# Block combining mLSTM, latent attention and gated output projections

A Trainium2 kernel in Tile, and a series of changes to it. Each change is traced through the code, then its result is given.

The kernel transposes and splits the input into high and low F32R halves (`hT`), and every projection is a three-matmul product `mm3` that accumulates in "acc" PSUM tiles over K while weights stream through the "raw", "whi" and "wlo" slots. A latent-attention branch runs over eight pairs of heads and an mLSTM branch over eight heads, and each stores its gated result in DRAM tiles that are later reloaded for `w_b` and `w_a`. The Scalar engine does the activations and many of the copies, the Vector and GpSimd engines do the elementwise work and the Vector engine the other copies, the Tensor engine does the matmuls and transposes, and the Sync queue issues the DMAs. Working tiles rotate through 24 "big" slots, 5 "tmp" slots and 8 PSUM banks, five for "acc" and three for "aux". All ordering between engines comes from the framework, which tracks each tile's readers and writers, emits the semaphores and frees a slot only after its last accessor.

## The inputs

The reference program's inputs, by name, type and shape:

~~~text
x: float32 [1, 512, 2048]
positions: int32 [1, 512]
norm_g: float32 [1, 2048]
w_in: float32 [1, 2048, 15440]
gate_bias: float32 [1, 16]
conv_w: float32 [1, 4, 2048]
mlstm_norm_g: float32 [1, 2048]
w_a: float32 [1, 2048, 2048]
q_lat_g: float32 [1, 512]
kv_lat_g: float32 [1, 512]
w_uq: float32 [1, 512, 3072]
w_ukv: float32 [1, 512, 4096]
q_norm_g: float32 [1, 192]
k_norm_g: float32 [1, 192]
w_b: float32 [1, 2048, 2048]
w_out: float32 [1, 2048, 2048]
~~~

## The kernel

This version passes the check below.

~~~python
import math
from contextlib import ExitStack
import numpy as np
import concourse.bass as bass
import concourse.tile as tile
from concourse import mybir
from concourse._compat import with_exitstack
F32 = mybir.dt.float32
F32R = mybir.dt.float32r
BF16 = mybir.dt.bfloat16
I32 = mybir.dt.int32
AF = mybir.ActivationFunctionType
ALU = mybir.AluOpType
AX = mybir.AxisListType
P = 128
S = 512
T = S // P
D = 2048
KD = D // P
EPS = 1e-6
MASKED = -1e30
H_A, DK_A, DV_A = 8, 128, 256
H_B, DN, DR, DVB = 16, 128, 64, 128
DHQ = DN + DR
LORA = 512
KL = LORA // P
OFF_QA, OFF_KA, OFF_VA, OFF_OA, OFF_IF, OFF_ZA = 0, 1024, 2048, 4096, 6144, 6160
OFF_C, OFF_ZB, OFF_GA, OFF_GB = 8208, 9296, 11344, 13392
NB_RAW, NB_W, NB_L, NB_BIG, NB_T, NB_ACC, NB_AUX = 4, 3, 2, 24, 5, 5, 3
@with_exitstack
def hybrid_kernel(
    ctx: ExitStack,
    tc: tile.TileContext,
    x, positions, norm_g, w_in, gate_bias, conv_w, mlstm_norm_g, w_a,
    q_lat_g, kv_lat_g, w_uq, w_ukv, q_norm_g, k_norm_g, w_b, w_out,
    ident_c, tri_c, mask_c, freq_c,
    out,
    probe=None,
):
    nc = tc.nc
    V, A, G, PE, SP = nc.vector, nc.scalar, nc.gpsimd, nc.tensor, nc.sync
    cst = ctx.enter_context(tc.tile_pool(name="cst", bufs=1))
    hp = ctx.enter_context(tc.tile_pool(name="hp", bufs=1))
    wp = ctx.enter_context(tc.tile_pool(name="wp", bufs=1))
    bp = ctx.enter_context(tc.tile_pool(name="bp", bufs=NB_BIG))
    tp = ctx.enter_context(tc.tile_pool(name="tp", bufs=NB_T))
    sp = ctx.enter_context(tc.tile_pool(name="sp", bufs=4))
    pa = ctx.enter_context(tc.tile_pool(name="pa", bufs=NB_ACC, space=bass.MemoryType.PSUM))
    pb = ctx.enter_context(tc.tile_pool(name="pb", bufs=NB_AUX, space=bass.MemoryType.PSUM))
    dp = ctx.enter_context(tc.tile_pool(name="dp", bufs=1, space=bass.MemoryType.DRAM))
    uid = [0]
    def nm(s):
        uid[0] += 1
        return f"{s}_{uid[0]}"
    def const(shape, dt, name):
        return cst.tile(shape, dt, tag=name, name=name)
    def big(shape, dt, name):
        return bp.tile(shape, dt, tag="big", name=nm(name))
    def tmp(n, name, dt=F32):
        return tp.tile([P, 516], dt, tag="tmp", name=nm(name))[:, :n]
    def small(shape, name, bufs=None):
        return sp.tile(shape, F32, tag=name, name=nm(name), bufs=bufs)
    def acc():
        return pa.tile([P, 512], F32, tag="acc", name=nm("acc"))
    def aux():
        return pb.tile([P, 512], F32, tag="aux", name=nm("aux"))
    def f32(ap):
        return ap.bitcast(F32)
    def split(dst_hi, dst_lo, src):
        A.copy(dst_hi, src)
        V.tensor_tensor(dst_lo, src, f32(dst_hi), ALU.subtract)
    def split_scaled(dst_hi, dst_lo, src, scale):
        A.activation(dst_hi, src, AF.Copy, scale=scale)
        V.scalar_tensor_tensor(dst_lo, src, scale, f32(dst_hi), ALU.mult, ALU.subtract)
    def mm3(ps, lh, ll, rh, rl, start, stop):
        PE.matmul(ps, lh, rh, start=start, stop=False)
        PE.matmul(ps, lh, rl, start=False, stop=False)
        PE.matmul(ps, ll, rh, start=False, stop=stop)
    def rsqrt(dst, a, n):
        y = small([P, n], "rs_y")
        t = small([P, n], "rs_t")
        G.tensor_tensor(y, a, mhalf[:, :n], ALU.pow)
        G.tensor_tensor(t, a, y, ALU.mult)
        G.tensor_tensor(t, t, y, ALU.mult)
        G.tensor_scalar(t, t, -0.5, 1.5, ALU.mult, ALU.add)
        G.tensor_tensor(dst, t, y, ALU.mult)
    def load_w(src, col, width, kn):
        per = max(1, 512 // width)
        hi = lo = None
        for k in range(kn):
            if k % per == 0:
                raw = wp.tile([P, per, width], F32, tag="raw", name=nm("raw"), bufs=NB_RAW)
                SP.dma_start(
                    raw,
                    src[k * P:(k + per) * P, col:col + width].rearrange("(r p) c -> p r c", p=P),
                )
                hi = wp.tile([P, per, width], F32R, tag="whi", name=nm("whi"), bufs=NB_W)
                lo = wp.tile([P, per, width], F32R, tag="wlo", name=nm("wlo"), bufs=NB_L)
                split(hi, lo, raw)
            yield hi[:, k % per, :], lo[:, k % per, :]
    def proj_tok(weights, width, lhs, kn, evac):
        ps = [acc() for _ in range(T)]
        for k, (wh, wl) in enumerate(weights):
            lh, ll = lhs(k)
            for t in range(T):
                mm3(ps[t][:, :width], lh[:, t * P:(t + 1) * P], ll[:, t * P:(t + 1) * P], wh, wl,
                    k == 0, k == kn - 1)
        for t in range(T):
            evac(t, ps[t][:, :width])
    def proj_ch(weights, nsub, rhs, kn, evac):
        ps = [acc() for _ in range(nsub)]
        for k, (wh, wl) in enumerate(weights):
            rh, rl = rhs(k)
            for s in range(nsub):
                mm3(ps[s], wh[:, s * P:(s + 1) * P], wl[:, s * P:(s + 1) * P], rh, rl,
                    k == 0, k == kn - 1)
        for s in range(nsub):
            evac(s, ps[s])
    ident = const([P, P], F32, "ident")
    SP.dma_start(ident, ident_c)
    ng = const([P, KD], F32, "ng")
    SP.dma_start(ng, norm_g.rearrange("o (k p) -> p (o k)", p=P))
    hT = {}
    ssx = const([P, KD, T], F32, "ssx")
    junk = const([P, 512], BF16, "junk")
    def make_h(k):
        xr = wp.tile([P, T, P], F32, tag="raw", name=nm("xr"), bufs=NB_RAW)
        SP.dma_start(xr, x[0, :, k * P:(k + 1) * P].rearrange("(t p) c -> p t c", p=P))
        ps = aux()
        for t in range(T):
            PE.transpose(ps[:, t * P:(t + 1) * P], xr[:, t, :], ident)
        hi = hp.tile([P, S], F32R, tag=f"hh{k}", name=nm("hh"))
        lo = hp.tile([P, S], F32R, tag=f"hl{k}", name=nm("hl"))
        split_scaled(hi, lo, ps, ng[:, k:k + 1])
        hT[k] = (hi, lo)
        sq = tmp(512, "sq")
        G.tensor_tensor(sq, xr.rearrange("p t c -> p (t c)"), xr.rearrange("p t c -> p (t c)"), ALU.mult)
        V.tensor_reduce(ssx[:, k, :], sq.rearrange("p (t c) -> p t c", t=T), AX.X, ALU.add)
    def get_h(k):
        if k not in hT:
            make_h(k)
        return hT[k]
    wg_raw = const([P, KD, 16], F32, "wg_raw")
    cq = [big([P, 2, 512], F32, "cq") for _ in range(2)]
    ckv = [big([P, 2, 512], F32, "ckv") for _ in range(2)]
    misc = const([P, T, 80], F32, "misc")
    def evac_c(g):
        def evac(t, ps):
            q, kv = cq[t // 2][:, t % 2, :], ckv[t // 2][:, t % 2, :]
            if g == 0:
                A.copy(q[:, 0:368], ps)
            elif g == 1:
                A.copy(q[:, 368:512], ps[:, 0:144])
                V.tensor_copy(kv[:, 0:224], ps[:, 144:368])
            else:
                A.copy(kv[:, 224:512], ps[:, 0:288])
                V.tensor_copy(misc[:, t, :], ps[:, 288:368])
        return evac
    def load_c2():
        for k in range(KD):
            raw = wp.tile([P, 352], F32, tag="raw", name=nm("raw"), bufs=NB_RAW)
            SP.dma_start(raw, w_in[k * P:(k + 1) * P, OFF_C + 736:OFF_C + 1088])
            hi = wp.tile([P, 368], F32R, tag="whi", name=nm("whi"), bufs=NB_W)
            lo = wp.tile([P, 368], F32R, tag="wlo", name=nm("wlo"), bufs=NB_L)
            split(hi[:, :352], lo[:, :352], raw)
            split(hi[:, 352:368], lo[:, 352:368], wg_raw[:, k, :])
            yield hi, lo
    proj_tok(load_w(w_in, OFF_C, 368, KD), 368, get_h, KD, evac_c(0))
    SP.dma_start(wg_raw, w_in[:, OFF_IF:OFF_IF + 16].rearrange("(k p) c -> p k c", p=P))
    mhalf = const([P, 32], F32, "mhalf")
    G.memset(mhalf, -0.5)
    ones = const([P, P], F32, "ones")
    G.memset(ones, 1.0)
    msx = const([P, T], F32, "msx")
    V.tensor_reduce(msx, ssx.rearrange("p j t -> p t j"), AX.X, ALU.add)
    V.tensor_scalar(msx, msx, 1.0 / D, EPS, ALU.mult, ALU.add)
    r = const([P, T], F32, "r")
    rsqrt(r, msx, T)
    r_half = const([P, T], F32, "r_half")
    V.tensor_scalar(r_half, r, 0.5, None, ALU.mult)
    rB = const([P, S], F32, "rB")
    ps_r = aux()
    for t in range(T):
        dg = tmp(P, "diag")
        V.tensor_scalar(dg, ident, r[:, t:t + 1], None, ALU.mult)
        PE.matmul(ps_r[:, t * P:(t + 1) * P], ones, dg, start=True, stop=True)
    A.copy(rB, ps_r)
    proj_tok(load_w(w_in, OFF_C + 368, 368, KD), 368, get_h, KD, evac_c(1))
    identb = const([P, P], BF16, "identb")
    V.tensor_copy(identb, ident)
    mask_f = tmp(P, "mask_f")
    SP.dma_start(mask_f, mask_c)
    maskb = const([P, P], BF16, "maskb")
    V.tensor_copy(maskb, mask_f)
    tri = const([P, P], F32, "tri")
    SP.dma_start(tri, tri_c)
    qlg = const([P, KL], F32, "qlg")
    SP.dma_start(qlg, q_lat_g.rearrange("o (k p) -> p (o k)", p=P))
    kvlg = const([P, KL], F32, "kvlg")
    SP.dma_start(kvlg, kv_lat_g.rearrange("o (k p) -> p (o k)", p=P))
    gqn = const([P, 1], F32, "gqn")
    SP.dma_start(gqn, q_norm_g[:, 0:DN].rearrange("o p -> p o"))
    gkn = const([P, 1], F32, "gkn")
    SP.dma_start(gkn, k_norm_g[:, 0:DN].rearrange("o p -> p o"))
    gqr = const([P, DR], F32, "gqr")
    SP.dma_start(gqr, q_norm_g[0:1, DN:DHQ].broadcast_to([P, DR]))
    gkr = const([P, DR], F32, "gkr")
    SP.dma_start(gkr, k_norm_g[0:1, DN:DHQ].broadcast_to([P, DR]))
    gbias = const([P, 16], F32, "gbias")
    SP.dma_start(gbias, gate_bias[0:1, :].broadcast_to([P, 16]))
    freq = const([P, 32], F32, "freq")
    SP.dma_start(freq, freq_c[0:1, :].broadcast_to([P, 32]))
    pos_i = const([P, T], I32, "pos_i")
    SP.dma_start(pos_i, positions.rearrange("o (t p) -> p (o t)", p=P))
    cw = const([P, KD, 4], F32, "cw")
    for j in range(4):
        SP.dma_start(cw[:, :, j], conv_w[0, j, :].rearrange("(k p) -> p k", p=P))
    mgh = const([P, KD], F32, "mgh")
    SP.dma_start(mgh, mlstm_norm_g.rearrange("o (k p) -> p (o k)", p=P))
    V.tensor_scalar(mgh, mgh, 0.5, None, ALU.mult)
    proj_tok(load_c2(), 368, get_h, KD, evac_c(2))
    pos_f = const([P, T], F32, "pos_f")
    V.tensor_copy(pos_f, pos_i)
    ropes = [tmp(512, "rope").rearrange("p (a n) -> p a n", a=4) for _ in range(2)]
    angf, jq, z2, sn = [ropes[0][:, a, :] for a in range(4)]
    cs, j4, qa = [ropes[1][:, a, :] for a in range(3)]
    ang = angf.rearrange("p (t f) -> p t f", t=T)
    for t in range(T):
        V.tensor_scalar(ang[:, t, :], freq, pos_f[:, t:t + 1], None, ALU.mult)
    MAGIC = 12582912.0
    V.tensor_scalar(jq, angf, float(np.float32(2.0 / math.pi)), MAGIC, ALU.mult, ALU.add)
    V.tensor_scalar(jq, jq, -MAGIC, None, ALU.add)
    rest = math.pi / 2
    parts = []
    for _ in range(4):
        m, e = math.frexp(rest)
        part = math.floor(m * 64) / 64 * 2.0 ** e
        parts.append(part)
        rest -= part
    parts.append(rest)
    for part in parts:
        V.scalar_tensor_tensor(angf, jq, -part, angf, ALU.mult, ALU.add)
    V.tensor_tensor(z2, angf, angf, ALU.mult)
    SC = [2.7557319e-06, -1.9841270e-04, 8.3333333e-03, -1.6666667e-01]
    CC = [-2.7557319e-07, 2.4801587e-05, -1.3888889e-03, 4.1666667e-02, -0.5]
    V.tensor_scalar(sn, z2, SC[0], None, ALU.mult)
    for c in SC[1:]:
        V.scalar_tensor_tensor(sn, sn, c, z2, ALU.add, ALU.mult)
    V.scalar_tensor_tensor(sn, sn, 1.0, angf, ALU.bypass, ALU.mult)
    V.tensor_tensor(sn, sn, angf, ALU.add)
    V.tensor_scalar(cs, z2, CC[0], None, ALU.mult)
    for c in CC[1:]:
        V.scalar_tensor_tensor(cs, cs, c, z2, ALU.add, ALU.mult)
    V.tensor_scalar(cs, cs, 1.0, None, ALU.add)
    V.tensor_scalar(j4, jq, 0.25, MAGIC, ALU.mult, ALU.add)
    V.tensor_scalar(j4, j4, -MAGIC, None, ALU.add)
    V.scalar_tensor_tensor(j4, j4, -4.0, jq, ALU.mult, ALU.add)
    V.tensor_tensor(qa, j4, j4, ALU.mult)
    V.tensor_scalar(qa, qa, -1.0, 1.0, ALU.mult, ALU.add)
    V.tensor_scalar(qa, qa, -1.0, None, ALU.max)
    qb = jq
    V.tensor_tensor(qb, qa, qa, ALU.mult)
    V.tensor_scalar(qb, qb, -1.0, 1.0, ALU.mult, ALU.add)
    V.tensor_tensor(qb, qb, j4, ALU.mult)
    sc_t = tmp(256, "sc_t").rearrange("p (a n) -> p a n", a=2)
    sinf, cosf = sc_t[:, 0], sc_t[:, 1]
    sin_t = sinf.rearrange("p (t f) -> p t f", t=T)
    cos_t = cosf.rearrange("p (t f) -> p t f", t=T)
    V.tensor_tensor(z2, sn, qb, ALU.mult)
    V.tensor_tensor(cosf, cs, qa, ALU.mult)
    V.tensor_tensor(cosf, cosf, z2, ALU.subtract)
    V.tensor_tensor(z2, cs, qb, ALU.mult)
    V.tensor_tensor(sinf, sn, qa, ALU.mult)
    V.tensor_tensor(sinf, sinf, z2, ALU.add)
    def rope_tables(g, tab):
        ta, tb = tab[:, 0], tab[:, 1]
        g1 = g[:, 0:32].unsqueeze(1).broadcast_to([P, T, 32])
        g2 = g[:, 32:64].unsqueeze(1).broadcast_to([P, T, 32])
        G.tensor_tensor(ta[:, :, 0:32], cos_t, g1, ALU.mult)
        G.tensor_tensor(ta[:, :, 32:64], cos_t, g2, ALU.mult)
        V.scalar_tensor_tensor(tb[:, :, 0:32], sin_t, -1.0, g2, ALU.mult, ALU.mult)
        G.tensor_tensor(tb[:, :, 32:64], sin_t, g1, ALU.mult)
        return ta, tb
    rqa, rqb = rope_tables(gqr, const([P, 2, T, DR], F32, "rq"))
    rka, rkb = rope_tables(gkr, tmp(512, "rk").rearrange("p (a t f) -> p a t f", a=2, t=T))
    krs2 = tmp(512, "kr").rearrange("p (a t f) -> p a t f", a=2, t=T)
    kr, krt = krs2[:, 0], krs2[:, 1]
    for t in range(T):
        V.tensor_scalar(kr[:, t, :], misc[:, t, 0:64], r[:, t:t + 1], None, ALU.mult)
    ssr = const([P, T], F32, "ssr")
    ssl = small([P, 2, T], "ssl", bufs=1)
    for t in range(T):
        A.activation(junk, cq[t // 2][:, t % 2, :], AF.Square, accum_out=ssl[:, 0, t:t + 1])
        A.activation(junk, ckv[t // 2][:, t % 2, :], AF.Square, accum_out=ssl[:, 1, t:t + 1])
        A.activation(junk[:, :DR], kr[:, t, :], AF.Square, accum_out=ssr[:, t:t + 1])
    msl = small([P, 2, T], "msl", bufs=1)
    V.tensor_scalar(ssl, ssl, 1.0 / LORA, None, ALU.mult)
    V.scalar_tensor_tensor(msl, msx.unsqueeze(1).broadcast_to([P, 2, T]), EPS, ssl, ALU.mult, ALU.add)
    scl = small([P, 2, T], "scl", bufs=1)
    rsqrt(scl.rearrange("p a t -> p (a t)"), msl.rearrange("p a t -> p (a t)"), 2 * T)
    latT = [[], []]
    for i, (c, gain) in enumerate(((cq, qlg), (ckv, kvlg))):
        for t in range(T):
            V.tensor_scalar(c[t // 2][:, t % 2, :], c[t // 2][:, t % 2, :], scl[:, i, t:t + 1], None, ALU.mult)
    for i, (c, gain) in enumerate(((cq, qlg), (ckv, kvlg))):
        for k in range(KL):
            ps = aux()
            for t in range(T):
                PE.transpose(ps[:, t * P:(t + 1) * P], c[t // 2][:, t % 2, k * P:(k + 1) * P], ident)
            lt = big([P, 2, S], F32R, "lat")
            split_scaled(lt[:, 0, :], lt[:, 1, :], ps, gain[:, k:k + 1])
            latT[i].append((lt[:, 0, :], lt[:, 1, :]))
    krope = const([P, T, DR], F32, "krope")
    G.tensor_tensor(krope, kr, rka, ALU.mult)
    G.tensor_tensor(krt[:, :, 0:32], kr[:, :, 32:64], rkb[:, :, 0:32], ALU.mult)
    G.tensor_tensor(krt[:, :, 32:64], kr[:, :, 0:32], rkb[:, :, 32:64], ALU.mult)
    G.tensor_tensor(krope, krope, krt, ALU.add)
    gb_d = [dp.tile([P, 2, S], F32, tag=f"gb{p}", name=f"gb{p}") for p in range(8)]
    ga_d = [dp.tile([P, 2, S], F32, tag=f"ga{p}", name=f"ga{p}") for p in range(8)]
    def pair_proj(p):
        qn = big([P, T, 2, DN], F32, "qn")
        qr = tmp(512, "qr").rearrange("p (t u f) -> p t u f", t=T, u=2)
        ss = small([P, 2, T, 2], "ss")
        def evac_q(t, ps):
            pv = ps.rearrange("p (u f) -> p u f", u=2)
            A.copy(qn[:, t], pv[:, :, 0:DN])
            V.tensor_copy(qr[:, t], pv[:, :, DN:DHQ])
            for u in range(2):
                A.activation(junk[:, :DHQ], pv[:, u, :], AF.Square, accum_out=ss[:, 0, t, u:u + 1])
        proj_tok(load_w(w_uq, p * 384, 384, KL), 384, lambda k: latT[0][k], KL, evac_q)
        kn = big([P, T, 2, DN], F32, "kn")
        vh = big([P, T, 2, DVB], F32R, "vh")
        vl = big([P, T, 2, DVB], F32R, "vl")
        def evac_kv(t, ps):
            pv = ps.rearrange("p (u w f) -> p u w f", u=2, w=2)
            V.tensor_copy(kn[:, t], pv[:, :, 0, :])
            split(vh[:, t], vl[:, t], pv[:, :, 1, :])
            for u in range(2):
                A.activation(junk[:, :DN], pv[:, u, 0, :], AF.Square, accum_out=ss[:, 1, t, u:u + 1])
        proj_tok(load_w(w_ukv, p * 512, 512, KL), 512, lambda k: latT[1][k], KL, evac_kv)
        ms = small([P, 2, T, 2], "ms")
        V.tensor_tensor(ss[:, 1], ss[:, 1], ssr.unsqueeze(2).broadcast_to([P, T, 2]), ALU.add)
        V.tensor_scalar(ms, ss, 1.0 / DHQ, EPS, ALU.mult, ALU.add)
        rs = small([P, 2, T, 2], "rs")
        rsqrt(rs.rearrange("p a t u -> p (a t u)"), ms.rearrange("p a t u -> p (a t u)"), 16)
        srq = small([P, T, 2], "srq")
        G.tensor_scalar(srq, rs[:, 0], DHQ ** -0.5, None, ALU.mult)
        qro = tmp(512, "qro").rearrange("p (t u f) -> p t u f", t=T, u=2)
        qrt = tmp(512, "qrt").rearrange("p (t u f) -> p t u f", t=T, u=2)
        def ub(tab):
            return tab.unsqueeze(2).broadcast_to([P, T, 2, tab.shape[-1]])
        G.tensor_tensor(qro, qr, ub(rqa), ALU.mult)
        G.tensor_tensor(qrt[:, :, :, 0:32], qr[:, :, :, 32:64], ub(rqb[:, :, 0:32]), ALU.mult)
        G.tensor_tensor(qrt[:, :, :, 32:64], qr[:, :, :, 0:32], ub(rqb[:, :, 32:64]), ALU.mult)
        G.tensor_tensor(qro, qro, qrt, ALU.add)
        krs = tmp(512, "krs").rearrange("p (t u f) -> p t u f", t=T, u=2)
        G.tensor_tensor(krs, ub(krope), rs[:, 1].unsqueeze(3).broadcast_to([P, T, 2, DR]), ALU.mult)
        G.tensor_tensor(kn, kn, rs[:, 1].unsqueeze(3).broadcast_to([P, T, 2, DN]), ALU.mult)
        return dict(qn=qn, kn=kn, vh=vh, vl=vl, qro=qro, krs=krs, srq=srq)
    def pair_gate(p):
        gz = big([P, 2, S], F32, "gz")
        def evac(s, ps):
            zz = tmp(512, "zz")
            V.tensor_tensor(zz, ps, rB, ALU.mult)
            th = tmp(512, "th")
            A.activation(th, zz, AF.Tanh, scale=0.5)
            V.scalar_tensor_tensor(gz[:, s, :], th, 1.0, zz, ALU.add, ALU.mult)
        proj_ch(load_w(w_in, OFF_ZB + p * 256, 256, KD), 2, get_h, KD, evac)
        return gz
    def transposed(src, scale, name):
        ps = aux()
        for t in range(T):
            PE.transpose(ps[:, t * P:(t + 1) * P], src(t), ident)
        o = big([P, 2, S], F32R, name)
        if scale is None:
            split(o[:, 0, :], o[:, 1, :], ps)
        else:
            split_scaled(o[:, 0, :], o[:, 1, :], ps, scale)
        return o
    def pair_rope(c):
        c["qrT"] = transposed(lambda t: c["qro"][:, t].rearrange("p u f -> p (u f)"), None, "qrT")
        c["krT"] = transposed(lambda t: c["krs"][:, t].rearrange("p u f -> p (u f)"), None, "krT")
    def head_attn(p, u, c, gz):
        if True:
            qrT, krT = c["qrT"], c["krT"]
            qnT = transposed(lambda t: c["qn"][:, t, u, :], gqn[:, 0:1], "qnT")
            knT = transposed(lambda t: c["kn"][:, t, u, :], gkn[:, 0:1], "knT")
            ur = slice(u * DR, (u + 1) * DR)
            pt_a = [big([P, 2, S], F32R, "pta") for _ in range(2)]
            pt_b = big([P, 2, 2, 256], F32R, "ptb")
            G.memset(f32(pt_b[:, :, 1, 0:P]), 0.0)
            for i in range(T):
                n = max(256, (i + 1) * P)
                ib = slice(i * P, (i + 1) * P)
                ps = aux()
                mm3(ps[:, :n], qnT[:, 0, ib], qnT[:, 1, ib], knT[:, 0, :n], knT[:, 1, :n], True, False)
                mm3(ps[:, :n], qrT[ur, 0, ib], qrT[ur, 1, ib], krT[ur, 0, :n], krT[ur, 1, :n], False, False)
                PE.matmul(ps[:, ib], identb, maskb, start=False, stop=True)
                n = (i + 1) * P
                nmx = small([P, 1], "nmx")
                V.tensor_reduce(nmx, ps[:, :n], AX.X, ALU.max, negate=True)
                sc = c["srq"][:, i, u:u + 1]
                V.tensor_tensor(nmx, nmx, sc, ALU.mult)
                pr = tmp(512, "pr")
                l = small([P, 1], "l")
                A.activation(pr[:, :n], ps[:, :n], AF.Exp, bias=nmx, scale=sc, accum_out=l)
                V.reciprocal(l, l)
                V.tensor_scalar(pr[:, :n], pr[:, :n], l, None, ALU.mult)
                ps = aux()
                for j in range(i + 1):
                    PE.transpose(ps[:, j * P:(j + 1) * P], pr[:, j * P:(j + 1) * P], ident)
                pv = ps.rearrange("p (j i) -> p j i", i=P)
                na = min(2, i + 1)
                split(pt_a[0][:, 0:na, ib], pt_a[1][:, 0:na, ib], pv[:, 0:na, :])
                if i >= 2:
                    nb = i - 1
                    ob = slice(i * P - 256, i * P - 256 + P)
                    split(pt_b[:, 0, 0:nb, ob], pt_b[:, 1, 0:nb, ob], pv[:, 2:2 + nb, :])
            po = aux()
            for j in range(T):
                if j < 2:
                    s0 = j * P
                    rh, rl = pt_a[0][:, j, s0:], pt_a[1][:, j, s0:]
                else:
                    s0 = 256
                    rh, rl = pt_b[:, 0, j - 2, :], pt_b[:, 1, j - 2, :]
                mm3(po[:, s0:], c["vh"][:, j, u, :], c["vl"][:, j, u, :], rh, rl, j == 0, j == T - 1)
            go = tmp(512, "go")
            V.tensor_tensor(go, po, gz[:, u, :], ALU.mult)
            SP.dma_start(gb_d[p][:, u, :], go)
    c, gz = pair_proj(0), pair_gate(0)
    for p in range(8):
        c_next = pair_proj(p + 1) if p < 7 else None
        pair_rope(c)
        head_attn(p, 0, c, gz)
        gz_next = pair_gate(p + 1) if p < 7 else None
        head_attn(p, 1, c, gz)
        c, gz = c_next, gz_next
    gt = small([P, T, 16], "gt", bufs=1)
    for t in range(T):
        V.scalar_tensor_tensor(gt[:, t, :], misc[:, t, 64:80], r[:, t:t + 1], gbias, ALU.mult, ALU.add)
    fp, ip = gt[:, :, 8:16], gt[:, :, 0:8]
    e = small([P, T, 8], "lg_e", bufs=1)
    V.scalar_tensor_tensor(e, fp, -1.0, fp, ALU.mult, ALU.max)
    A.activation(e, e, AF.Exp, scale=-1.0)
    zq = small([P, T, 8], "lg_z", bufs=1)
    V.tensor_scalar(zq, e, 2.0, None, ALU.add)
    V.reciprocal(zq, zq)
    V.tensor_tensor(zq, zq, e, ALU.mult)
    wq = small([P, T, 8], "lg_w", bufs=1)
    V.tensor_tensor(wq, zq, zq, ALU.mult)
    V.tensor_scalar(e, wq, 1.0 / 17.0, None, ALU.mult)
    for n in range(7, 0, -1):
        V.scalar_tensor_tensor(e, e, 1.0 / (2 * n + 1), wq, ALU.add, ALU.mult)
    V.scalar_tensor_tensor(e, e, 1.0, zq, ALU.add, ALU.mult)
    V.tensor_scalar(wq, fp, 0.0, None, ALU.min)
    lf = const([P, T, 8], F32, "lf")
    V.scalar_tensor_tensor(lf, e, -2.0, wq, ALU.mult, ALU.add)
    lfT = tmp(512, "lfT")[:8, :]
    iT = tmp(512, "iT")[:8, :]
    mT = tmp(512, "mT")[:8, :]
    nT = const([8, S], F32, "nT")
    ps = aux()
    ps2 = aux()
    for t in range(T):
        PE.transpose(ps[:8, t * P:(t + 1) * P], lf[:, t, :], ident)
        PE.transpose(ps2[:8, t * P:(t + 1) * P], gt[:, t, 0:8], ident)
    V.tensor_copy(lfT, ps[:8, :])
    V.tensor_copy(iT, ps2[:8, :])
    V.tensor_tensor_scan(mT, lfT, iT, 0.0, ALU.add, ALU.max)
    ps = aux()
    for t in range(T):
        PE.matmul(ps[:8, t * P:(t + 1) * P], lf[:, t, :], tri, start=True, stop=True)
    V.tensor_tensor(nT, mT, ps[:8, :], ALU.subtract)
    ps = aux()
    lff = lf.rearrange("p t h -> p (t h)")
    PE.matmul(ps[:, 0:32], tri, lff, start=True, stop=True)
    PE.matmul(ps[:, 32:64], ones, lff, start=True, stop=True)
    for t in range(T):
        PE.transpose(ps[:, 64 + 8 * t:72 + 8 * t], mT[:, t * P:(t + 1) * P], ident[:8, :8])
    gs = const([P, T, 8], F32, "gs")
    V.tensor_copy(gs.rearrange("p t h -> p (t h)"), ps[:, 32:64])
    emm = const([P, T, 8], F32, "emm")
    A.activation(emm.rearrange("p t h -> p (t h)"), ps[:, 64:96], AF.Exp, scale=-1.0)
    ab = const([P, T, T, 8], F32, "ab")
    for j in range(T):
        V.tensor_tensor(ab[:, j, j, :], ip[:, j, :], ps[:, 8 * j:8 * j + 8], ALU.subtract)
        for i in range(j + 1, T):
            V.tensor_tensor(ab[:, j, i, :], ab[:, j, i - 1, :], gs[:, i - 1, :], ALU.add)
    def reload(src):
        res = []
        for p in range(8):
            hi = big([P, 2, S], F32R, "ghi")
            lo = big([P, 2, S], F32R, "glo")
            for s in range(2):
                raw = wp.tile([P, S], F32, tag="raw", name=nm("raw"), bufs=NB_RAW)
                SP.dma_start(raw, src[p][:, s, :])
                split(hi[:, s, :], lo[:, s, :], raw)
                res.append((hi[:, s, :], lo[:, s, :]))
        return res
    def gate_tanh(col):
        th = [tmp(512, "gth") for _ in range(2)]
        def evac(s, ps):
            V.tensor_tensor(th[s], ps, rB, ALU.mult)
            A.activation(th[s], th[s], AF.Tanh, scale=0.5)
        proj_ch(load_w(w_in, col, 256, KD), 2, get_h, KD, evac)
        return th
    u_t = []
    gB = None
    for d in range(8):
        th = gate_tanh(OFF_GB + d * 256)
        if gB is None:
            gB = reload(gb_d)
        u = big([P, 2, S], F32, "u")
        def evac_b(s, ps, th=th, u=u):
            V.scalar_tensor_tensor(u[:, s, :], th[s], 1.0, ps, ALU.add, ALU.mult)
        proj_ch(load_w(w_b, d * 256, 256, KD), 2, lambda k: gB[k], KD, evac_b)
        u_t.append(u)
    def conv_qk(p, base, blk):
        res = []
        def evac(s, ps):
            k = blk + 2 * p + s
            xp = tmp(516, "xp")
            G.memset(xp[:, 0:3], 0.0)
            V.tensor_tensor(xp[:, 3:515], ps, rB, ALU.mult)
            cv = tmp(512, "cv")
            V.tensor_scalar(cv, xp[:, 3:515], cw[:, k, 3:4], None, ALU.mult)
            for j in range(3):
                V.scalar_tensor_tensor(cv, xp[:, j:j + S], cw[:, k, j:j + 1], cv, ALU.mult, ALU.add)
            th = tmp(512, "th")
            A.activation(th, cv, AF.Tanh, scale=0.5)
            V.scalar_tensor_tensor(cv, th, 1.0, cv, ALU.add, ALU.mult)
            o = big([P, 2, S], F32R, "qkT")
            split(o[:, 0, :], o[:, 1, :], cv)
            res.append(o)
        proj_ch(load_w(w_in, base + p * 256, 256, KD), 2, get_h, KD, evac)
        return res
    def head_proj(h):
        vh = big([P, T, 258], F32R, "vh")
        vl = big([P, T, 258], F32R, "vl")
        G.memset(f32(vh[:, :, 256:257]), 1.0)
        G.memset(f32(vh[:, :, 257:258]), 0.0)
        G.memset(f32(vl[:, :, 256:258]), 0.0)
        def evac_v(t, ps):
            split_scaled(vh[:, t, 0:256], vl[:, t, 0:256], ps, r[:, t:t + 1])
        proj_tok(load_w(w_in, OFF_VA + h * 256, 256, KD), 256, get_h, KD, evac_v)
        og = big([P, T, 256], F32, "og")
        def evac_o(t, ps):
            A.activation(og[:, t, :], ps, AF.Tanh, scale=r_half[:, t:t + 1])
        proj_tok(load_w(w_in, OFF_OA + h * 256, 256, KD), 256, get_h, KD, evac_o)
        def evac_z(t, ps):
            tz = tmp(256, "tz")
            A.activation(tz, ps, AF.Tanh, scale=r_half[:, t:t + 1])
            V.scalar_tensor_tensor(tz, tz, 1.0, ps, ALU.add, ALU.mult)
            V.scalar_tensor_tensor(og[:, t, :], og[:, t, :], 1.0, tz, ALU.add, ALU.mult)
        proj_tok(load_w(w_in, OFF_ZA + h * 256, 256, KD), 256, get_h, KD, evac_z)
        return vh, vl, og
    def head_mlstm(h, qT, kT, vh, vl, og):
        pn = aux()
        PE.matmul(pn, ident[:8, h:h + 1].broadcast_to([8, P]), nT, start=True, stop=True)
        wd_a = big([P, 2, S], F32, "wda")
        wd_b = big([P, 2, 256], F32, "wdb")
        pt_a = [big([P, 2, S], F32R, "sta") for _ in range(2)]
        pt_b = big([P, 2, 2, 256], F32R, "stb")
        def dst(j):
            if j < 2:
                return wd_a[:, j, j * P:], pt_a[0][:, j, j * P:], pt_a[1][:, j, j * P:]
            o = (j - 2) * P
            return wd_b[:, j - 2, o:], pt_b[:, 0, j - 2, o:], pt_b[:, 1, j - 2, o:]
        for j in range(T):
            wd, sh, sl = dst(j)
            n = S - j * P
            V.tensor_scalar(wd[:, 0:P], pn[:, j * P:(j + 1) * P], ab[:, j, j, h:h + 1], None, ALU.max)
            for i in range(j, T):
                o = (i - j) * P
                A.activation(wd[:, o:o + P], wd[:, 0:P] if i == j else pn[:, i * P:(i + 1) * P], AF.Exp,
                             bias=ab[:, j, i, h:h + 1], scale=-1.0)
            G.affine_select(wd[:, 0:P], wd[:, 0:P], [[1, P]], ALU.is_ge, 0.0, base=0, channel_multiplier=-1)
            ps = aux()
            jb = slice(j * P, (j + 1) * P)
            i0 = min(j * P, 256)
            mm3(ps[:, i0:], kT[:, 0, jb], kT[:, 1, jb], qT[:, 0, i0:], qT[:, 1, i0:], True, True)
            V.scalar_tensor_tensor(wd, ps[:, j * P:], 0.25 * DK_A ** -0.5, wd, ALU.mult, ALU.mult)
            split(sh, sl, wd)
        num = big([P, T, 258], F32, "num")
        ss = small([P, T], "ssn")
        for i in range(T):
            ps = aux()
            for j in range(i + 1):
                _, sh, sl = dst(j)
                o = slice((i - j) * P, (i - j + 1) * P)
                mm3(ps[:, :258], sh[:, o], sl[:, o], vh[:, j, :], vl[:, j, :], j == 0, j == i)
            A.copy(num[:, i, :], ps[:, :258])
            A.activation(junk[:, :256], ps[:, :256], AF.Square, accum_out=ss[:, i:i + 1])
        den = small([P, T], "den")
        V.scalar_tensor_tensor(den, num[:, :, 256], -1.0, num[:, :, 256], ALU.mult, ALU.max)
        V.tensor_tensor(den, den, emm[:, :, h], ALU.max)
        V.reciprocal(den, den)
        ms = small([P, T], "msn")
        V.tensor_tensor(ms, ss, den, ALU.mult)
        V.scalar_tensor_tensor(ms, ms, 1.0 / DV_A, den, ALU.mult, ALU.mult)
        V.tensor_scalar(ms, ms, EPS, None, ALU.add)
        rs = small([P, T], "rsn")
        rsqrt(rs, ms, T)
        V.tensor_tensor(rs, rs, den, ALU.mult)
        V.tensor_tensor(rs, rs, r, ALU.mult)
        for t in range(T):
            V.scalar_tensor_tensor(og[:, t, :], num[:, t, 0:256], rs[:, t:t + 1], og[:, t, :], ALU.mult, ALU.mult)
        for s in range(2):
            ps = aux()
            for t in range(T):
                PE.transpose(ps[:, t * P:(t + 1) * P], og[:, t, s * P:(s + 1) * P], ident)
            go = tmp(512, "go")
            A.activation(go, ps, AF.Copy, scale=mgh[:, 2 * h + s:2 * h + s + 1])
            SP.dma_start(ga_d[h][:, s, :], go)
    for p in range(4):
        qs = conv_qk(p, OFF_QA, 0)
        ks = conv_qk(p, OFF_KA, 8)
        for u in range(2):
            h = 2 * p + u
            head_mlstm(h, qs[u], ks[u], *head_proj(h))
    gA = None
    for d in range(8):
        th = gate_tanh(OFF_GA + d * 256)
        if gA is None:
            gA = reload(ga_d)
        u = u_t[d]
        def evac_a(s, ps, th=th, u=u):
            V.scalar_tensor_tensor(th[s], th[s], 1.0, ps, ALU.add, ALU.mult)
            V.tensor_tensor(u[:, s, :], u[:, s, :], th[s], ALU.add)
        proj_ch(load_w(w_a, d * 256, 256, KD), 2, lambda k: gA[k], KD, evac_a)
    yT = {}
    def get_y(k):
        if k not in yT:
            hi = hp.tile([P, S], F32R, tag=f"hh{k}", name=nm("yh"))
            lo = hp.tile([P, S], F32R, tag=f"hl{k}", name=nm("yl"))
            split(hi, lo, u_t[k // 2][:, k % 2, :])
            yT[k] = (hi, lo)
        return yT[k]
    for n in range(4):
        nb = slice(n * 512, (n + 1) * 512)
        def evac_out(t, ps):
            xo = tmp(512, "xo")
            SP.dma_start(xo, x[0, t * P:(t + 1) * P, nb])
            V.scalar_tensor_tensor(xo, ps, 0.25, xo, ALU.mult, ALU.add)
            SP.dma_start(out[0, t * P:(t + 1) * P, nb], xo)
        proj_tok(load_w(w_out, n * 512, 512, KD), 512, get_y, KD, evac_out)
_INS = ["x", "positions", "norm_g", "w_in", "gate_bias", "conv_w", "mlstm_norm_g", "w_a",
        "q_lat_g", "kv_lat_g", "w_uq", "w_ukv", "q_norm_g", "k_norm_g", "w_b", "w_out"]
_STACKED = {"w_in", "w_a", "w_uq", "w_ukv", "w_b", "w_out"}
def _constants():
    theta = np.float32(-math.log(10000.0)) * np.arange(0, DR, 2, dtype=np.float32) / np.float32(DR)
    freq = np.exp(theta.astype(np.float64)).astype(np.float32)
    i = np.arange(P)
    return {
        "ident_c": np.eye(P, dtype=np.float32),
        "tri_c": (i[:, None] <= i[None, :]).astype(np.float32),
        "mask_c": np.where(i[None, :] <= i[:, None], 0.0, MASKED).astype(np.float32),
        "freq_c": freq[None, :],
    }
def kernel(**inputs):
    import concourse.bacc as _bacc
    from concourse.bass_utils import run_bass_kernel_spmd as _run
    nc = _bacc.Bacc("TRN2", target_bir_lowering=False, num_devices=1)
    arrays, args = {}, []
    for name in _INS:
        a = np.ascontiguousarray(inputs[name])
        if name in _STACKED:
            a = a[0]
        arrays[f"in_{name}"] = a
    arrays.update({f"in_{n}": a for n, a in _constants().items()})
    for name, a in arrays.items():
        args.append(nc.dram_tensor(name, a.shape, mybir.dt.from_np(a.dtype), kind="ExternalInput").ap())
    args.append(nc.dram_tensor("out_0", (1, S, D), F32, kind="ExternalOutput").ap())
    with tile.TileContext(nc) as tc:
        hybrid_kernel(tc, *args)
    r = _run(nc, [arrays], core_ids=[0])
    return r.results[0]["out_0"]
~~~

## The check

Each version is built for the chip and then run in the instruction-level simulator with its race detector on. The run must end, and the outputs must be finite and agree with the reference within bounds. A version can fail by a data race (a PSUM bank conflict among them), a semaphore race, a deadlock, NaN or inf, wrong values, a read of memory that it has not written, or a refusal by the build. The simulator fills memory that was never written with NaN and refuses most reads of bytes that still belong to an earlier tile. Tile gives a tile its slot at its first write; tiles of one tag take their slots in the order in which the code first writes them, while other ready work may be reordered; a deadlock over slots is found when the kernel is built.

## Change 1, to the kernel above

~~~diff
--- before.py
+++ after.py
@@ -80,10 +80,9 @@
         y = small([P, n], "rs_y")
         t = small([P, n], "rs_t")
         G.tensor_tensor(y, a, mhalf[:, :n], ALU.pow)
-        G.tensor_tensor(t, a, y, ALU.mult)
-        G.tensor_tensor(t, t, y, ALU.mult)
-        G.tensor_scalar(t, t, -0.5, 1.5, ALU.mult, ALU.add)
-        G.tensor_tensor(dst, t, y, ALU.mult)
+        V.tensor_tensor(t, a, y, ALU.mult)
+        V.scalar_tensor_tensor(t, t, -0.5, y, ALU.mult, ALU.mult)
+        V.scalar_tensor_tensor(dst, t, 1.5, y, ALU.add, ALU.mult)
     def load_w(src, col, width, kn):
         per = max(1, 512 // width)
         hi = lo = None
~~~

The change moves the refinement step of rsqrt after the pow from GpSimd to the Vector engine and folds its four instructions into three. Two things are to be checked: whether the three Vector instructions still leave y * (1.5 - 0.5 * a * y * y) in dst with t rewritten in place, and whether the Vector reads of y are ordered after the GpSimd pow that writes it.

`V.tensor_tensor(t, a, y, ALU.mult)` leaves a*y in `t`. `V.scalar_tensor_tensor(t, t, -0.5, y, ALU.mult, ALU.mult)` multiplies `t` by -0.5 and then by `y`, giving -0.5*a*y*y. The last line adds 1.5 and multiplies by `y`, so `dst` receives y * (1.5 - 0.5*a*y*y). The rewrite of `t` reads and writes the same n columns element by element. The callers pass `msx`/`r`, `msl`/`scl` and `ms`/`rs`, so `dst` is never the tile of `a`.

`y` has one writer, the GpSimd `ALU.pow`, and three Vector readers. Both `y` and `t` are pool tiles, so the framework records each read after write and puts a semaphore wait before the first Vector read. The steps through `t` get the same treatment, which they need: the Trainium skill's page "VectorE: DVE Perf Modes" says the pipeline drain alone does not make a same-engine read after write safe. Tags `rs_y` and `rs_t` have 4 slots each, and a slot is freed only after its Vector readers. Both places hold.

Verdict: it passes the check.

Result: the version passed the check.

## Change 2, on top of change 1

~~~diff
--- before.py
+++ after.py
@@ -376,12 +376,10 @@
         else:
             split_scaled(o[:, 0, :], o[:, 1, :], ps, scale)
         return o
-    def pair_rope(c):
-        c["qrT"] = transposed(lambda t: c["qro"][:, t].rearrange("p u f -> p (u f)"), None, "qrT")
-        c["krT"] = transposed(lambda t: c["krs"][:, t].rearrange("p u f -> p (u f)"), None, "krT")
-    def head_attn(p, u, c, gz):
-        if True:
-            qrT, krT = c["qrT"], c["krT"]
+    def pair_attn(p, c, gz):
+        qrT = transposed(lambda t: c["qro"][:, t].rearrange("p u f -> p (u f)"), None, "qrT")
+        krT = transposed(lambda t: c["krs"][:, t].rearrange("p u f -> p (u f)"), None, "krT")
+        for u in range(2):
             qnT = transposed(lambda t: c["qn"][:, t, u, :], gqn[:, 0:1], "qnT")
             knT = transposed(lambda t: c["kn"][:, t, u, :], gkn[:, 0:1], "knT")
             ur = slice(u * DR, (u + 1) * DR)
@@ -427,14 +425,10 @@
             go = tmp(512, "go")
             V.tensor_tensor(go, po, gz[:, u, :], ALU.mult)
             SP.dma_start(gb_d[p][:, u, :], go)
-    c, gz = pair_proj(0), pair_gate(0)
     for p in range(8):
-        c_next = pair_proj(p + 1) if p < 7 else None
-        pair_rope(c)
-        head_attn(p, 0, c, gz)
-        gz_next = pair_gate(p + 1) if p < 7 else None
-        head_attn(p, 1, c, gz)
-        c, gz = c_next, gz_next
+        c = pair_proj(p)
+        gz = pair_gate(p)
+        pair_attn(p, c, gz)
     gt = small([P, T, 16], "gt", bufs=1)
     for t in range(T):
         V.scalar_tensor_tensor(gt[:, t, :], misc[:, t, 64:80], r[:, t:t + 1], gbias, ALU.mult, ALU.add)
~~~

The change replaces the interleaved schedule of pair_proj, pair_gate, pair_rope and head_attn with one pair at a time, merging the last two into pair_attn. Two things are to be checked: whether the NB_T slots of "tmp" can keep qro and krs live across pair_gate while zz and th rotate, and whether the NB_BIG slots of "big" cover every tile that pair_attn needs live together.

`pair_proj` writes "tmp" tiles in the order `qr`, `qro`, `qrt`, `krs`. `qr` and `qrt` are last read by the GpSimd lines that build `qro`, so their slots return to the free pool without waiting for anything in `pair_gate`. `qro` and `krs` then hold 2 of the NB_T = 5 slots. Each `evac` call in `pair_gate` holds one `zz` and one `th`, and both are released after the write to `gz[:, s, :]`. Three slots serve those two tiles, and the transposes in `pair_attn` free the other two.

For "big", `latT` holds 2 x KL = 8 tiles. `qn`, `kn`, `vh`, `vl` and `gz` make 13, and `qrT` and `krT` make 15. One head adds `qnT`, `knT`, two `pt_a` and one `pt_b`, which gives 20 of NB_BIG = 24. The second head's tiles take the 4 spare slots and then wait for releases from the first head. The first head's readers need nothing of the second, so that wait ends. The next pair's `qn` likewise waits only on readers of the current pair. No circle forms.

Verdict: it passes the check.

Result: the version passed the check.

## Change 3, on top of change 2

~~~diff
--- before.py
+++ after.py
@@ -80,9 +80,10 @@
         y = small([P, n], "rs_y")
         t = small([P, n], "rs_t")
         G.tensor_tensor(y, a, mhalf[:, :n], ALU.pow)
-        V.tensor_tensor(t, a, y, ALU.mult)
-        V.scalar_tensor_tensor(t, t, -0.5, y, ALU.mult, ALU.mult)
-        V.scalar_tensor_tensor(dst, t, 1.5, y, ALU.add, ALU.mult)
+        G.tensor_tensor(t, a, y, ALU.mult)
+        G.tensor_tensor(t, t, y, ALU.mult)
+        G.tensor_scalar(t, t, -0.5, 1.5, ALU.mult, ALU.add)
+        G.tensor_tensor(dst, t, y, ALU.mult)
     def load_w(src, col, width, kn):
         per = max(1, 512 // width)
         hi = lo = None
@@ -343,7 +344,7 @@
         rs = small([P, 2, T, 2], "rs")
         rsqrt(rs.rearrange("p a t u -> p (a t u)"), ms.rearrange("p a t u -> p (a t u)"), 16)
         srq = small([P, T, 2], "srq")
-        G.tensor_scalar(srq, rs[:, 0], DHQ ** -0.5, None, ALU.mult)
+        V.tensor_scalar(srq, rs[:, 0], DHQ ** -0.5, None, ALU.mult)
         qro = tmp(512, "qro").rearrange("p (t u f) -> p t u f", t=T, u=2)
         qrt = tmp(512, "qrt").rearrange("p (t u f) -> p t u f", t=T, u=2)
         def ub(tab):
~~~

The change returns the refinement step of rsqrt to four GpSimd instructions and computes srq on the Vector engine. Two things are to be checked: whether the Vector read of rs[:, 0] for srq is ordered after the GpSimd instruction that writes rs, and whether the four instructions leave y * (1.5 - 0.5 * a * y * y) in dst with t rewritten in place.

`rsqrt` receives `rs` as its 16-column view, and its last line is now `G.tensor_tensor(dst, t, y, ALU.mult)` on GpSimd. `rs[:, 0]` is the first 8 of those columns, so the Vector line that writes `srq` overlaps the GpSimd output. The framework finds the overlap in the tile's access history and makes the Vector instruction wait on the GpSimd instruction's semaphore. The Trainium skill's page "GPSIMD Engine Reference" states that such an instruction completes only when all eight cores are done and their writes have landed. `srq` therefore reads finished values, and `DHQ ** -0.5` is the same factor.

In the refinement, `t` takes a*y, then a*y*y, then -0.5*a*y*y + 1.5 through the two operations of `G.tensor_scalar`, and `dst` takes that times `y`. Each rewrite of `t` covers the same elements it reads. All operands span the same 128 partitions, so each core touches only its own 16 and no step reads what another core wrote. The result is y * (1.5 - 0.5*a*y*y).

Verdict: it passes the check.

Result: the version passed the check.
